# Second MLP product phase: the residual accumulator split into two tiles, pools placed on other sides, and the loads, operand differences and last stores rescheduled

A Trainium2 kernel in Tile, reviewed for correctness before it was run.

## The reference

~~~python
import jax, jax.numpy as jnp
from jax import lax
import numpy as np
D_MODEL = 1024
BATCH = 1
SEQ = 1024
DEPTH = 1
GRID_W = 64
D_MIX = 2 * D_MODEL
SSM_HEADS = 16
SSM_HEAD_DIM = 64
D_SSM = SSM_HEADS * SSM_HEAD_DIM
SSM_GROUPS = 2
HEADS_PER_GROUP = SSM_HEADS // SSM_GROUPS
D_STATE = 128
D_CONV = 5
CHUNK = 128
CONV_DIM = D_SSM + 2 * SSM_GROUPS * D_STATE
NA_HEADS = 16
NA_HEAD_DIM = 64
D_NA = NA_HEADS * NA_HEAD_DIM
NA_MAX_ROWS = 8
NA_COLS = 16
D_FF = 4 * D_MODEL
PROJ_DIM = D_SSM + CONV_DIM + 2 * SSM_HEADS + 3 * D_NA
EPS = 1e-5
kernel_name = "hymba_ssd_natten_sqrelu_block"
def rmsnorm(x, w):
    xf = x.astype(jnp.float32)
    y = xf * lax.rsqrt(jnp.mean(xf * xf, axis=-1, keepdims=True) + EPS)
    return (y * w.astype(jnp.float32)).astype(x.dtype)
def depthwise_conv_centred(u, w, b):
    pad_l = (D_CONV - 1) // 2
    out = lax.conv_general_dilated(
        u, w.astype(u.dtype)[:, None, :], window_strides=(1,),
        padding=[(pad_l, D_CONV - 1 - pad_l)],
        dimension_numbers=("NWC", "WIO", "NWC"),
        feature_group_count=u.shape[-1])
    return out + b.astype(u.dtype)
def ssd_chunked(xdt, log_a, b_mat, c_mat):
    bsz, t = xdt.shape[:2]
    nc = t // CHUNK
    xc = xdt.astype(jnp.float32).reshape(bsz, nc, CHUNK, SSM_GROUPS, HEADS_PER_GROUP, SSM_HEAD_DIM)
    ac = log_a.astype(jnp.float32).reshape(bsz, nc, CHUNK, SSM_GROUPS, HEADS_PER_GROUP)
    bc = b_mat.astype(jnp.float32).reshape(bsz, nc, CHUNK, SSM_GROUPS, D_STATE)
    cc = c_mat.astype(jnp.float32).reshape(bsz, nc, CHUNK, SSM_GROUPS, D_STATE)
    a_cum = jnp.cumsum(ac, axis=2)
    seg = a_cum[:, :, :, None] - a_cum[:, :, None, :]
    lower = jnp.tril(jnp.ones((CHUNK, CHUNK), dtype=bool))[None, None, :, :, None, None]
    decay = jnp.exp(jnp.where(lower, seg, -jnp.inf))
    cb = jnp.einsum("bclgn,bcsgn->bclsg", cc, bc)
    y_diag = jnp.einsum("bclsge,bcsgep->bclgep", cb[..., None] * decay, xc)
    decay_to_end = jnp.exp(a_cum[:, :, -1:] - a_cum)
    chunk_states = jnp.einsum("bclgn,bclgep->bcgepn", bc, xc * decay_to_end[..., None])
    chunk_decay = jnp.exp(a_cum[:, :, -1])
    def step(h, inp):
        s_c, d_c = inp
        return d_c[..., None, None] * h + s_c, h
    h0 = jnp.zeros((bsz, SSM_GROUPS, HEADS_PER_GROUP, SSM_HEAD_DIM, D_STATE), jnp.float32)
    _, h_in = lax.scan(step, h0, (jnp.moveaxis(chunk_states, 1, 0), jnp.moveaxis(chunk_decay, 1, 0)))
    h_in = jnp.moveaxis(h_in, 0, 1)
    y_off = jnp.einsum("bclgn,bcgepn->bclgep", cc, h_in) * jnp.exp(a_cum)[..., None]
    return (y_diag + y_off).reshape(bsz, t, SSM_GROUPS, HEADS_PER_GROUP, SSM_HEAD_DIM)
def ssd_mixer(z, xbc, dt_raw, conv_w, conv_b, dt_bias_f, dt_bias_b, a_log_f, a_log_b, d_skip, norm_w):
    bsz, t, _ = xbc.shape
    xbc = jax.nn.silu(depthwise_conv_centred(xbc, conv_w, conv_b))
    xs, b_mat, c_mat = jnp.split(xbc, [D_SSM, D_SSM + SSM_GROUPS * D_STATE], axis=-1)
    xs = xs.astype(jnp.float32).reshape(bsz, t, SSM_GROUPS, HEADS_PER_GROUP, SSM_HEAD_DIM)
    b_mat = b_mat.reshape(bsz, t, SSM_GROUPS, D_STATE)
    c_mat = c_mat.reshape(bsz, t, SSM_GROUPS, D_STATE)
    dt_f_raw, dt_b_raw = jnp.split(dt_raw.astype(jnp.float32), 2, axis=-1)
    dt_f = jax.nn.softplus(dt_f_raw + dt_bias_f.astype(jnp.float32)).reshape(bsz, t, SSM_GROUPS, HEADS_PER_GROUP)
    dt_b = jax.nn.softplus(dt_b_raw + dt_bias_b.astype(jnp.float32)).reshape(bsz, t, SSM_GROUPS, HEADS_PER_GROUP)
    a_f = -jnp.exp(a_log_f.astype(jnp.float32)).reshape(SSM_GROUPS, HEADS_PER_GROUP)
    a_b = -jnp.exp(a_log_b.astype(jnp.float32)).reshape(SSM_GROUPS, HEADS_PER_GROUP)
    flip = lambda u: jnp.flip(u, axis=1)
    y_f = ssd_chunked(xs * dt_f[..., None], dt_f * a_f, b_mat, c_mat)
    y_b = flip(ssd_chunked(flip(xs * dt_b[..., None]), flip(dt_b * a_b), flip(b_mat), flip(c_mat)))
    y = y_f + y_b + d_skip.astype(jnp.float32).reshape(SSM_GROUPS, HEADS_PER_GROUP)[..., None] * xs
    gw = D_SSM // SSM_GROUPS
    g = y.reshape(bsz, t, SSM_GROUPS, gw) * jax.nn.silu(z.astype(jnp.float32)).reshape(bsz, t, SSM_GROUPS, gw)
    g = g * lax.rsqrt(jnp.mean(g * g, axis=-1, keepdims=True) + EPS)
    g = g * norm_w.astype(jnp.float32).reshape(SSM_GROUPS, gw)
    return g.reshape(bsz, t, D_SSM).astype(z.dtype)
def neighbourhood_attention(q, k, v, q_norm_w, k_norm_w, rpb):
    bsz, t, _ = q.shape
    rows = t // GRID_W
    kh = min(NA_MAX_ROWS, rows)
    q = rmsnorm(q.reshape(bsz, t, NA_HEADS, NA_HEAD_DIM), q_norm_w) * (NA_HEAD_DIM ** -0.5)
    k = rmsnorm(k.reshape(bsz, t, NA_HEADS, NA_HEAD_DIM), k_norm_w)
    qg = q.reshape(bsz, rows, GRID_W, NA_HEADS, NA_HEAD_DIM)
    kg = k.reshape(bsz, rows, GRID_W, NA_HEADS, NA_HEAD_DIM)
    vg = v.reshape(bsz, rows, GRID_W, NA_HEADS, NA_HEAD_DIM)
    col = jnp.arange(GRID_W)
    c0 = jnp.clip(col - NA_COLS // 2, 0, GRID_W - NA_COLS)
    col_win = c0[:, None] + jnp.arange(NA_COLS)
    col_rel = col_win - col[:, None] + (NA_COLS - 1)
    def row_block(i):
        r0 = jnp.clip(i - kh // 2, 0, rows - kh)
        q_i = lax.dynamic_index_in_dim(qg, i, axis=1, keepdims=False)
        k_rows = lax.dynamic_slice_in_dim(kg, r0, kh, axis=1)
        v_rows = lax.dynamic_slice_in_dim(vg, r0, kh, axis=1)
        k_win = k_rows[:, :, col_win]
        v_win = v_rows[:, :, col_win]
        row_rel = r0 + jnp.arange(kh) - i + (NA_MAX_ROWS - 1)
        bias = rpb[:, row_rel[None, :, None], col_rel[:, None, :]]
        s = jnp.einsum("bjhd,bajchd->bhjac", q_i, k_win).astype(jnp.float32) + bias.astype(jnp.float32)[None]
        p = jax.nn.softmax(s.reshape(bsz, NA_HEADS, GRID_W, kh * NA_COLS), axis=-1)
        p = p.reshape(bsz, NA_HEADS, GRID_W, kh, NA_COLS).astype(v.dtype)
        return jnp.einsum("bhjac,bajchd->bjhd", p, v_win)
    out = lax.map(row_block, jnp.arange(rows))
    return jnp.moveaxis(out, 0, 1).reshape(bsz, t, D_NA)
def hybrid_layer(x, norm_mix_w, w_in, conv_w, conv_b, dt_bias_fwd, dt_bias_bwd, a_log_fwd, a_log_bwd,
                 d_skip, ssm_norm_w, q_norm_w, k_norm_w, rel_pos_bias, w_out, norm_mlp_w, w_mlp_in, w_mlp_out):
    h = rmsnorm(x, norm_mix_w)
    proj = h @ w_in
    offs = np.cumsum([D_SSM, CONV_DIM, 2 * SSM_HEADS, D_NA, D_NA]).tolist()
    z, xbc, dt_raw, q, k, v = jnp.split(proj, offs, axis=-1)
    y_ssm = ssd_mixer(z, xbc, dt_raw, conv_w, conv_b, dt_bias_fwd, dt_bias_bwd,
                      a_log_fwd, a_log_bwd, d_skip, ssm_norm_w)
    y_na = neighbourhood_attention(q, k, v, q_norm_w, k_norm_w, rel_pos_bias)
    x = x + jnp.concatenate([y_ssm, y_na.astype(y_ssm.dtype)], axis=-1) @ w_out
    h = rmsnorm(x, norm_mlp_w)
    return x + jnp.square(jax.nn.relu(h @ w_mlp_in)) @ w_mlp_out
def setup_inputs(seed: int = 0) -> dict:
    key = jax.random.key(seed)
    ks = jax.random.split(key, 20)
    f32 = jnp.float32
    L = DEPTH
    nrm = lambda k, shape, s: jax.random.normal(k, shape, f32) * s
    dt0 = jnp.exp(jax.random.uniform(ks[4], (L, 2, SSM_HEADS), f32, np.log(1e-3), np.log(1e-1)))
    dt_bias = dt0 + jnp.log(-jnp.expm1(-dt0))
    a_log = jnp.log(jax.random.uniform(ks[5], (L, 2, SSM_HEADS), f32, 1.0, 16.0))
    return {
        "x": jax.random.normal(ks[0], (BATCH, SEQ, D_MODEL), f32),
        "norm_mix_w": 1.0 + nrm(ks[1], (L, D_MODEL), 0.02),
        "w_in": nrm(ks[2], (L, D_MODEL, PROJ_DIM), D_MODEL ** -0.5),
        "conv_w": nrm(ks[3], (L, D_CONV, CONV_DIM), D_CONV ** -0.5),
        "conv_b": nrm(ks[6], (L, CONV_DIM), 0.02),
        "dt_bias_fwd": dt_bias[:, 0],
        "dt_bias_bwd": dt_bias[:, 1],
        "a_log_fwd": a_log[:, 0],
        "a_log_bwd": a_log[:, 1],
        "d_skip": 1.0 + nrm(ks[7], (L, SSM_HEADS), 0.02),
        "ssm_norm_w": 1.0 + nrm(ks[8], (L, D_SSM), 0.02),
        "q_norm_w": 1.0 + nrm(ks[9], (L, NA_HEAD_DIM), 0.02),
        "k_norm_w": 1.0 + nrm(ks[10], (L, NA_HEAD_DIM), 0.02),
        "rel_pos_bias": nrm(ks[11], (L, NA_HEADS, 2 * NA_MAX_ROWS - 1, 2 * NA_COLS - 1), 0.1),
        "w_out": nrm(ks[12], (L, D_MIX, D_MODEL), D_MIX ** -0.5),
        "norm_mlp_w": 1.0 + nrm(ks[13], (L, D_MODEL), 0.02),
        "w_mlp_in": nrm(ks[14], (L, D_MODEL, D_FF), D_MODEL ** -0.5),
        "w_mlp_out": nrm(ks[15], (L, D_FF, D_MODEL), D_FF ** -0.5),
    }
def reference(x, norm_mix_w, w_in, conv_w, conv_b, dt_bias_fwd, dt_bias_bwd, a_log_fwd, a_log_bwd,
              d_skip, ssm_norm_w, q_norm_w, k_norm_w, rel_pos_bias, w_out, norm_mlp_w, w_mlp_in, w_mlp_out):
    for layer in range(DEPTH):
        x = hybrid_layer(x, norm_mix_w[layer], w_in[layer], conv_w[layer], conv_b[layer],
                         dt_bias_fwd[layer], dt_bias_bwd[layer], a_log_fwd[layer], a_log_bwd[layer],
                         d_skip[layer], ssm_norm_w[layer], q_norm_w[layer], k_norm_w[layer],
                         rel_pos_bias[layer], w_out[layer], norm_mlp_w[layer],
                         w_mlp_in[layer], w_mlp_out[layer])
    return x
_drawn_inputs = setup_inputs
def setup_inputs(seed=0):
    import zlib
    import numpy as np
    out = dict(_drawn_inputs(seed))
    spreads = {}
    factors = {'norm_mix_w': 2.885,
     'conv_b': 2.881,
     'd_skip': 8.0,
     'ssm_norm_w': 5.012,
     'q_norm_w': 8.0,
     'k_norm_w': 8.0,
     'rel_pos_bias': 6.867,
     'norm_mlp_w': 3.349}
    for name, (base, spread) in spreads.items():
        noise = np.random.default_rng([zlib.crc32(name.encode()), seed]).standard_normal(out[name].shape)
        drawn = base * np.exp(spread * noise) if base else spread * noise
        out[name] = __import__('jax').numpy.asarray(drawn.astype(out[name].dtype))
    for name, factor in factors.items():
        out[name] = (out[name] * factor).astype(out[name].dtype)
    return out
~~~

## The kernel before

This version passed the check below.

Parts that the change does not touch are left out, as marked.

~~~python
from contextlib import ExitStack
import numpy as np
import concourse.bass as bass
import concourse.tile as tile
from concourse import mybir
from concourse._compat import with_exitstack
F32 = mybir.dt.float32
F32R = mybir.dt.float32r
BF16 = mybir.dt.bfloat16
I32 = mybir.dt.int32
AF = mybir.ActivationFunctionType
ALU = mybir.AluOpType
PSUM = bass.MemoryType.PSUM
DRAM = bass.MemoryType.DRAM
P = 128
T = 1024
D = 1024
NT = T // P
KD = D // P
PROJ = 5664
OFF_Z, OFF_X, OFF_DT, OFF_Q, OFF_K, OFF_V = 0, 1024, 2560, 2592, 3616, 4640
DFF = 4096
EPS = 1e-5
NEG = -1.0e30
HD = 64
# ... lines 26 to 72 left out
):
    nc = tc.nc
    mul, add, sub = ALU.mult, ALU.add, ALU.subtract
    cp = ctx.enter_context(tc.tile_pool(name="cp", bufs=1))
    wp = ctx.enter_context(tc.tile_pool(name="wp", bufs=1))
    ps = ctx.enter_context(tc.tile_pool(name="ps", bufs=1, space=PSUM))
    dr = ctx.enter_context(tc.tile_pool(name="dr", bufs=1, space=DRAM))
    phase = {}
    def enter_phase(ph, i, mm, extra):
        phase["ps"] = ph.enter_context(
            tc.tile_pool(name=f"ps{i}", bufs=1, space=PSUM, reuse_waits="tile")
# ... lines 84 to 89 left out
        if extra:
            wx = ph.enter_context(tc.tile_pool(name=f"wx{i}", bufs=1, reuse_waits="tile"))
            phase["w"] += [wx] * extra
            phase["r"] += [wx]
    def ps_mm(name="mm"):
        return phase["ps"].tile([P, 512], F32, tag="mm", name=name, bufs=phase["mm"])
    def ps_tp(name="tp"):
        return ps.tile([P, 512], F32, tag="tp", name=name, bufs=2)
    def ps_s(name="s"):
        return ps.tile([P, 512], F32, tag="s", name=name, bufs=2)
    def ps_v(name="v"):
        return phase["ps"].tile([P, 512], F32, tag="v", name=name, bufs=phase["v"])
    q_dr = dr.tile([8, 4, HD, T], F32, name="q_dr")
    k_dr = dr.tile([2, 2, 4, P, T], F32, name="k_dr")
    v_dr = dr.tile([NT, P, 16, 2, HD], F32, name="v_dr")
    sz_dr = dr.tile([NT, P, D], F32, name="sz_dr")
    xs_dr = dr.tile([NT, P, D], F32, name="xs_dr")
    y1_dr = dr.tile([NT, P, D], F32, name="y1_dr")
    y_dr = dr.tile([NT, P, D], F32, name="y_dr")
    na_dr = dr.tile([NT, P, D], F32, name="na_dr")
    cum_dr = dr.tile([2, P, P], F32, name="cum_dr")
    t2_dr = dr.tile([16, 16, 8, 384], F32, name="t2_dr")
    t1_dr = dr.tile([16, 8, 31, 24], F32, name="t1_dr")
    ident = cp.tile([P, P], F32, name="ident")
    half = cp.tile([P, 8], F32, name="half")
    nc.gpsimd.memset(half, -0.5)
    def load_w(view, lo_eng, n=1024):
# ... lines 117 to 120 left out
        raw = rpool.tile(
            [P, 1024], F32, tag="wraw", name="wraw", bufs=phase["r"].count(rpool)
        )
        hi = pool.tile([P, 1024], F32R, tag="wh", name="wh", bufs=nb)
        lo = pool.tile([P, 1024], F32R, tag="wl", name="wl", bufs=nb)
# ... lines 126 to 155 left out
    def split_from_psum(hi, lo, src, scalar=None):
        if scalar is None:
            nc.scalar.activation(hi, src, AF.Copy)
            nc.vector.tensor_tensor(lo, src, hi.bitcast(F32), op=sub)
        else:
            nc.scalar.activation(hi, src, AF.Copy, scale=scalar)
            nc.vector.scalar_tensor_tensor(
# ... lines 163 to 169 left out
    def inv_rms(pool, ss, n, width, tag):
        r = pool.tile([P, width], F32, tag=tag, name=tag, bufs=2)
        nc.gpsimd.tensor_scalar(r, ss, 1.0 / n, EPS, op0=mul, op1=add)
        nc.gpsimd.tensor_tensor(r, r, half[:, 0:width], op=ALU.pow)
        return r
    def transpose_split(th, tl, t, hn):
        for g in range(2):
            pt = (ps_tp if g else ps_s)("ptn")
            for j in range(4):
                k = 4 * g + j
# ... lines 180 to 182 left out
            dst = (slice(None), slice(4 * g, 4 * g + 4), slice(t * P, (t + 1) * P))
            split_from_psum(th[dst], tl[dst], pt.rearrange("p (j t) -> p j t", j=4))
    with ExitStack() as ph:
        enter_phase(ph, 1, 3, 1)
        hp = ph.enter_context(tc.tile_pool(name="hp", bufs=1))
        hTh = hp.tile([P, KD, T], F32R, name="hTh")
        hTl = hp.tile([P, KD, T], F32R, name="hTl")
        sp = ph.enter_context(tc.tile_pool(name="sp", bufs=1, side="right"))
        bT = sp.tile([P, 2, T], F32, name="bT")
        cT = sp.tile([P, 2, T], F32, name="cT")
        bNh = sp.tile([P, NT, 2, P], F32R, name="bNh")
        bNl = sp.tile([P, NT, 2, P], F32R, name="bNl")
        acum = sp.tile([P, 2, NT, 16], F32, name="acum")
        c1 = sp.tile([P, 2, NT, 16], F32, name="c1")
        e1 = sp.tile([P, 2, NT, 16], F32, name="e1")
        ed = sp.tile([P, 2, NT, 16], F32, name="ed")
        wd = sp.tile([P, 2, NT, 16], F32, name="wd")
        dt = sp.tile([P, 2, NT, 16], F32, name="dt")
        rcol = cp.tile([P, NT], F32, name="rcol")
        with ExitStack() as p0:
            xp = p0.enter_context(tc.tile_pool(name="xp", bufs=2, side="right", reuse_waits="tile"))
            wb = xp.tile([P, D], F32, name="wb", bufs=1)
            ssq = xp.tile([P, NT], F32, name="ssq", bufs=1)
# ... lines 206 to 212 left out
            for t in range(NT):
                xt = xp.tile([P, D], F32, tag="xt", name="xt", bufs=6)
                xts.append(xt)
                hn = xp.tile([P, D], F32, tag="hn", name="hn", bufs=2)
                eng = nc.gpsimd if t in (2, 5) else nc.vector
                for h in range(2):
                    s = slice(h * 512, (h + 1) * 512)
# ... lines 220 to 242 left out
        prow = sp.tile([82, P], F32, name="prow", bufs=1)
# ... lines 244 to 251 left out
        pcol = cp.tile([P, 82], F32, name="pcol")
# ... lines 253 to 256 left out
        cst = sp.tile([P, 3, P], F32, name="cst")
        nc.sync.dma_start(cst, cst_d[:, P:].rearrange("p (a f) -> p a f", a=3))
        tri_f, tri_b, ones = (cst[:, i] for i in range(3))
        lmask = sp.tile([P, P], I32, name="lmask")
        nc.sync.dma_start(lmask, lmask_d)
        dsk = sp.tile([P, 16], F32, name="dsk")
# ... lines 263 to 268 left out
        with ExitStack() as p1:
            qp = p1.enter_context(tc.tile_pool(name="qp", bufs=2, side="right", reuse_waits="tile"))
            rrow = qp.tile([P, T], F32, name="rrow", bufs=1)
            for h in range(2):
                dg = qp.tile([P, 4, P], F32, tag="dg", name="dg", bufs=1)
# ... lines 274 to 282 left out
            def decays():
                wraw = qp.tile([P, KD, 32], F32, tag="smxr", name="wraw", bufs=1)
# ... lines 285 to 287 left out
                wdt = qp.tile([P, KD, 2, 32], F32R, tag="xn", name="wdt")
# ... lines 289 to 292 left out
                dtT = qp.tile([P, T], F32, tag="acc", name="dtT")
# ... lines 294 to 316 left out
                bias = qp.tile([P, 2, 16], F32, name="bias", bufs=1)
                nega = qp.tile([P, 2, 16], F32, name="nega", bufs=1)
# ... lines 319 to 323 left out
                def tmp(name):
                    return qp.tile(sm, F32, tag="sm" + name, name=name, bufs=1)
# ... lines 326 to 339 left out
                nc.vector.tensor_scalar(nega, nega, -1.0, None, op0=mul)
                tt = tmp("tt")
                nc.vector.tensor_scalar(tt, u, 2.0, None, op0=add)
                nc.vector.reciprocal(tt, tt)
                nc.vector.tensor_tensor(tt, tt, u, op=mul)
                t2 = tmp("t2")
                nc.vector.tensor_tensor(t2, tt, tt, op=mul)
                pl = tmp("pl")
                nc.vector.tensor_scalar(pl, t2, 1.0 / 17, None, op0=mul)
                for n in (15, 13, 11, 9, 7, 5, 3):
                    nc.vector.scalar_tensor_tensor(pl, pl, 1.0 / n, t2, op0=add, op1=mul)
                nc.vector.scalar_tensor_tensor(pl, pl, 1.0, tt, op0=add, op1=mul)
                nc.vector.tensor_scalar(xr, xr, 0.0, None, op0=ALU.max)
                nc.vector.scalar_tensor_tensor(dt, pl, 2.0, xr, op0=mul, op1=add)
# ... lines 354 to 372 left out
                cum = qp.tile([P, 256], F32, name="cum", bufs=1)
# ... lines 374 to 376 left out
            def xbc(fts):
                todo = []
                for ft in fts:
                    eng = nc.gpsimd if ft > 7 else nc.vector
                    get = early.get(ft) or load_w_col(w_in[0], OFF_X + ft * P, P, eng)
                    ub = qp.tile([P, T + 4], F32, tag="ub", name="ub")
# ... lines 383 to 397 left out
            def conv(ft, ub):
                def tap(k):
                    return pcol[:, k * 12 + ft : k * 12 + ft + 1]
                acc = qp.tile([P, T], F32, tag="acc", name="acc")
                nc.scalar.activation(
                    acc,
                    ub[:, 0:T],
                    AF.Identity,
# ... lines 406 to 408 left out
                for k in range(1, 5):
                    nc.vector.scalar_tensor_tensor(
                        acc, ub[:, k : k + T], tap(k), acc, op0=mul, op1=add
                    )
                dst = acc if ft < 8 else (bT, cT)[(ft - 8) // 2][:, ft % 2, :]
                nc.scalar.activation(dst, acc, AF.Silu)
                if ft >= 10:
                    return
                xn = qp.tile([P, NT, P], F32, tag="xn", name="xn") if ft < 8 else None
                for g in range(2):
# ... lines 419 to 427 left out
                    if ft < 8:
                        nc.scalar.copy(xn[:, 4 * g : 4 * g + 4, :], pv)
                    else:
                        s = (slice(None), slice(4 * g, 4 * g + 4), ft - 8)
                        split_from_psum(bNh[s], bNl[s], pv)
# ... lines 433 to 445 left out
            for g in range(2):
                get = load_w_nat(w_in[0], 0, KD, OFF_Z + 512 * g, nc.vector)
                for t in range(NT):
# ... lines 449 to 452 left out
                    zs = qp.tile([P, 512], F32, tag="zs", name="zs")
# ... lines 454 to 459 left out
        with ExitStack() as p2:
            qp = p2.enter_context(tc.tile_pool(name="qs", bufs=2, side="right", reuse_waits="tile"))
            zt = qp.tile([P, 192], F32, tag="y1", name="zt")
# ... lines 463 to 475 left out
            def decay_state(d, c, g, xw):
                prev = st[d][g]
                pS = ps_s("pS")
                xh = qp.tile([P, 512], F32R, tag="xh", name="xh", bufs=1)
                xl = qp.tile([P, 512], F32R, tag="xl", name="xl", bufs=1)
                nc.scalar.activation(xh, xw, AF.Copy)
                nc.vector.tensor_tensor(xl, xw, xh.bitcast(F32), op=sub)
                mm3(pS, bNh[:, c, g, :], bNl[:, c, g, :], xh, xl, True, True)
                new = prev and prev[0]
                if prev is None:
                    new = qp.tile([P, 512], F32, tag=f"st{d}{g}", name="st", bufs=1)
                    nc.vector.tensor_copy(new, pS)
                else:
                    dec = ed[:, d, c, 8 * g : 8 * g + 8]
                    nc.gpsimd.tensor_tensor(h8(new), h8(new), hb(dec), op=mul)
                    nc.vector.tensor_tensor(new, new, pS, op=add)
                sh = qp.tile([P, 512], F32R, tag=f"sh{g}", name="sh", bufs=1)
                sl = qp.tile([P, 512], F32R, tag=f"sl{g}", name="sl", bufs=1)
# ... lines 494 to 496 left out
            def carried(d, c, g):
                py = ps_s("py")
                ct = cT[:, g, c * P : (c + 1) * P]
                ch = qp.tile([P, P], F32R, tag="ch", name="ch", bufs=2)
                cl = qp.tile([P, P], F32R, tag="cl", name="cl", bufs=2)
# ... lines 502 to 504 left out
                yo = qp.tile([P, 512], F32, tag="yo", name="yo", bufs=1)
# ... lines 506 to 508 left out
            def gated(y1, c, g):
                gs = slice(g * 512, (g + 1) * 512)
                sz = qp.tile([P, 512], F32, tag="sz", name="sz")
                nc.sync.dma_start(sz, sz_dr[c, :, gs])
                nc.vector.tensor_tensor(y1, y1, sz, op=mul)
                ss = qp.tile([P, 1], F32, tag="ss", name="ss")
# ... lines 515 to 518 left out
            def backward(c, g):
                hs = slice(8 * g, 8 * g + 8)
                cs = slice(c * P, (c + 1) * P)
                xs = qp.tile([P, 512], F32, tag="xs", name="xs")
# ... lines 523 to 529 left out
                cd = qp.tile([P, 1], F32, tag="cd", name="cd")
# ... lines 531 to 533 left out
                cf = qp.tile([P, 8], F32, tag="cf", name="cf")
# ... lines 535 to 538 left out
                for q in range(2):
                    h0 = 8 * g + 4 * q
                    rb = qp.tile([P, 2, 4, P], F32, tag="rb", name="rb", bufs=2)
                    r0 = c * 16 + h0
                    nc.sync.dma_start(
                        rb.rearrange("p d h s -> p d (h s)"),
                        cum_dr[:, r0 : r0 + 4, :]
                        .rearrange("d h s -> d (h s)")
                        .partition_broadcast(P),
                    )
                    for d in range(2):
                        nc.gpsimd.tensor_tensor(
                            rb[:, d],
                            rb[:, d],
                            c1[:, d, c, h0 : h0 + 4].unsqueeze(2).broadcast_to([P, 4, P]),
                            op=sub,
                        )
                    nc.vector.copy_predicated(
                        rb[:, 0],
                        lmask.unsqueeze(1).broadcast_to([P, 4, P]),
                        rb[:, 1],
                    )
                    nc.scalar.activation(rb[:, 0], rb[:, 0], AF.Exp)
                    gm = rb[:, 0]
                    nc.vector.tensor_tensor(
                        gm, rb[:, 0], cb.unsqueeze(1).broadcast_to([P, 4, P]), op=mul
                    )
                    for j in range(4):
# ... lines 567 to 574 left out
                y1 = qp.tile([P, 512], F32, tag="y1", name="y1")
# ... lines 576 to 582 left out
                else:
                    if c > 0:
                        yf = qp.tile([P, 512], F32, tag="yo", name="yf", bufs=1)
# ... lines 586 to 588 left out
                if c > 0:
                    xw = qp.tile([P, 512], F32, tag="xw", name="xw", bufs=1)
                    nc.gpsimd.tensor_tensor(h8(xw), h8(xs), hb(wd[:, 1, c, hs]), op=mul)
                    decay_state(1, c, g, xw)
            def forward(c, g):
# ... lines 594 to 599 left out
                if c >= NT // 2:
                    y1 = qp.tile([P, 512], F32, tag="y1", name="y1")
# ... lines 602 to 604 left out
                if c < NT - 1:
                    xs = qp.tile([P, 512], F32, tag="xs", name="xs")
                    nc.sync.dma_start(xs, xs_dr[c, :, gs])
                    xw = qp.tile([P, 512], F32, tag="xw", name="xw", bufs=1)
# ... lines 609 to 622 left out
            def normed_split(pt, rt, w):
                qn = hp.tile([P, 512], F32, tag="qn", name="qn", bufs=2)
                nc.scalar.activation(qn, pt, AF.Square, scale=rt)
                ss = hp.tile([P, 8], F32, tag="sq", name="sq", bufs=2)
# ... lines 627 to 635 left out
                hl = hp.tile([P, 2, 512], F32R, tag="hl", name="hl", bufs=2)
                split_from_psum(hl[:, 0], hl[:, 1], tp, w)
                return hl.bitcast(F32).rearrange("f a (p t) -> f a p t", p=4)
            for g in range(2):
# ... lines 640 to 657 left out
                for b, pt, rt in qkv_proj(OFF_V, g):
                    hl = hp.tile([P, 8, 2, HD], F32R, tag="hl", name="hl", bufs=2)
                    split_from_psum(hl[:, :, 0], hl[:, :, 1], h8(pt), rt)
                    nc.scalar.dma_start(v_dr[b, :, 8 * g : 8 * g + 8], hl.bitcast(F32))
    ORD = (1, 2, 6, 5, 7, 3, 4)
# ... lines 663 to 666 left out
    def ring_tile(key, pools, tags, dts):
# ... lines 668 to 670 left out
        return [
            pool.tile([P, 1024], d, tag=t, name=t, bufs=pools.count(pool))
# ... lines 673 to 677 left out
    x2_dr = dr.tile([NT, P, D], F32, name="x2_dr")
    act_dr = [dr.tile([7, P, 4, 512], F32, name=f"act_dr{i}") for i in range(4)]
    x2s = ExitStack()
    x2p = x2s.enter_context(tc.tile_pool(name="x2p", bufs=1, reuse_waits="tile"))
    x2 = x2p.tile([P, NT, D], F32, name="x2")
    b0s = ExitStack()
    with ExitStack() as ph:
        enter_phase(ph, 2, 2, 0)
        b0 = b0s.enter_context(
            tc.tile_pool(name="b0", bufs=2, side="right", reuse_waits="tile")
        )
        pa = ExitStack()
        yp, cb, yt, b1, ap = (
            pa.enter_context(
                tc.tile_pool(name=n, bufs=2, side="right", reuse_waits="tile")
# ... lines 693 to 695 left out
        nam = cb.tile([P, 7 * P], F32, name="nam", bufs=1)
# ... lines 697 to 700 left out
        def w_out_part(part, yt):
            for f in range(4 * part + len(yt), 4 * part + 4):
                yl = yp.tile([P, T], F32R, tag="yl", name="yl", bufs=4)
                yh = yp.tile([P, T], F32R, tag="yh", name="yh", bufs=4)
                yf = yl.bitcast(F32)
                if f < 8:
# ... lines 707 to 719 left out
                    for h in range(2):
# ... lines 721 to 723 left out
                        )
                else:
                    nc.sync.dma_start(yf, na_dr[f - 8])
                    split_na(yh, yl, yf, nc.gpsimd)
# ... lines 728 to 745 left out
        def fill(n=1):
            while filler and n:
                try:
                    next(filler[0])
# ... lines 750 to 752 left out
        def load_qkv(p):
            bp = (b0, b1)[p % 2]
            q = bp.tile([P, 2, T], F32R, tag="q", name="q", bufs=1)
            nc.sync.dma_start(q.bitcast(F32), q_dr[p].rearrange("(h a) d t -> (a d) h t", h=2))
            k = bp.tile([P, 2, T], F32R, tag="k", name="k", bufs=1)
# ... lines 758 to 761 left out
            kl = bp.tile([P, 2 - p % 2, T], F32R, tag="kl", name="kl", bufs=1)[:, 0]
            nc.sync.dma_start(kl.bitcast(F32), k_dr[p // 4, 1, p % 4])
            v = bp.tile([P, NT, 2, P], F32R, tag="v", name="v", bufs=1)
# ... lines 765 to 770 left out
        def bias_for(h):
            if h % 2 == 0:
                raw = cb.tile([P, 2, 384], F32, tag="braw", name="braw", bufs=1)
# ... lines 774 to 777 left out
            mb = cb.tile([P, 7 * P], F32, tag="mb", name="mb")
# ... lines 779 to 788 left out
        pth = ap.tile([P, NT, 3, P], F32R, name="pth", bufs=1)
        ptl = ap.tile([P, NT, 3, P], F32R, name="ptl", bufs=1)
        def attend(hh, mb, q, k, kl, v, yT):
            hp = slice(HD * hh, HD * hh + HD)
            nmx = ap.tile([P, 8], F32, tag="nmx", name="nmx")
            den = ap.tile([P, 8], F32, tag="den", name="den")
            pv = [ps_v("pv0"), None]
            def weigh(g):
                b0, b1 = max(g - 1, 0), min(g + 2, NT)
                for i in range(2):
# ... lines 799 to 801 left out
                    first, last = g == 3 * i, g == 4 + 3 * i
                    if first and i:
                        pv[1] = ps_v("pv1")
                    for pt in (pth, ptl):
                        pvm = nc.tensor.matmul(
                            pv[i][:, (c0 - 4 * i) * P : (c1 - 4 * i) * P],
                            lhsT=v[:, g, hh],
                            rhs=pt[:, g, c0 - g + 1 : c1 - g + 1, :],
                            start=first and pt is pth,
                            stop=last and pt is ptl,
                            skip_group_check=True,
                        )
# ... lines 814 to 820 left out
            for b in range(NT):
                g0, g1 = max(b - 1, 0), min(b + 2, NT)
                m = g1 - g0
                n = m * P
                o = (3 if b == 0 else 5 if b == NT - 1 else 0) * P
                qs, ks = slice(b * P, (b + 1) * P), slice(g0 * P, g1 * P)
                pt = ps_s("psc")
# ... lines 828 to 833 left out
                pr = ap.tile([P, 384], F32, tag="pr", name="pr", bufs=5)
# ... lines 835 to 878 left out
        for p in range(8):
            q, k, kl, v = load_qkv(p)
            if p == 7:
                for j, tag in enumerate(("q", "k", "v")):
                    hl = b0.tile([P, 2, T], F32R, tag=tag, name="hl", bufs=1)
# ... lines 884 to 887 left out
            yT = yt.tile([P, T], F32, tag="yT", name="yT", bufs=1)
# ... lines 889 to 892 left out
            else:
                hl = b0.tile([P, 2, T], F32R, tag="kl", name="hl", bufs=1)
# ... lines 895 to 902 left out
        wq, hA = (
            b0s.enter_context(tc.tile_pool(name=n, bufs=1, side="right", reuse_waits="tile"))
# ... lines 905 to 907 left out
        def hc_tile(i, n):
            if i in (5, 6):
                tag = {(6, 0): "q", (6, 1): "k", (5, 0): "v", (5, 1): "kl"}[i, n]
                return b0.tile([P, 4, 512], F32R, tag=tag, name=f"h{i}", bufs=1)
            return hA.tile([P, 4, 512], F32R, tag=f"h{i}{n}", name=f"h{i}")
        def side_pair(i, n):
            t = hA.tile([P, 2, 1024], F32R, tag=f"h{i}{n}", name="wside")
# ... lines 915 to 917 left out
        np_ = ph.enter_context(tc.tile_pool(name="np", bufs=2, reuse_waits="tile"))
        wb = np_.tile([P, D], F32, name="wb2", bufs=1)
        nc.sync.dma_start(wb, norm_mlp_w.partition_broadcast(P)[:, 0, :])
        h1 = []
        for k2 in range(2):
            raw = wp.tile([P, 1024], F32, tag="wraw", name="wraw", bufs=2)
# ... lines 924 to 932 left out
            return h1[k // 2][0][:, s], h1[k // 2][1][:, s]
        def turned(src, i, t, tag):
            pt = tag("ptn")
            for j in range(4):
                nc.tensor.transpose(pt[:, j * P : (j + 1) * P], src[:, j * P : (j + 1) * P], ident)
            s = (slice(None), slice(None), slice(t * P, t * P + P))
            split_from_psum(hc[i][0][s], hc[i][1][s], pt.rearrange("p (j t) -> p j t", j=4))
        def factors(t):
            if t < 4:
                turned(x2[:, t, 0:512], 1, t, ps_tp)
                turned(x2[:, t, 512:1024], 2, t, ps_s)
                return
            u, v = x2[:, t - 4, :], x2[:, t, :]
            turned(v[:, 512:1024], 3, t - 4, ps_tp)
            for o, p, q in (
                (u[:, 0:512], v[:, 0:512], u[:, 0:512]),
                (v[:, 0:512], v[:, 512:1024], v[:, 0:512]),
                (v[:, 512:1024], v[:, 512:1024], u[:, 0:512]),
                (u[:, 512:1024], u[:, 512:1024], v[:, 512:1024]),
            ):
                nc.vector.tensor_tensor(o, p, q, op=sub)
        before = None
        for t in (0, 4, 1, 5, 2, 6, 3, 7):
            xt = x2[:, t, :]
            for h, get in enumerate((get0, get1)):
                pt = ps_mm("po")
                s = slice(t * P, (t + 1) * P)
                for k in range(4):
                    yh, yl = last[k]
                    mm3(pt, yh[:, s], yl[:, s], *get(k), k == 0, k == 3)
                d = xt[:, h * 512 : (h + 1) * 512]
                nc.vector.tensor_tensor(d, d, pt, op=add)
            nc.sync.dma_start(x2_dr[t], xt)
            jk = np_.tile([P, D], BF16, tag="jk", name="jk", bufs=1)
            ss = np_.tile([P, 1], F32, tag="ss", name="ss")
            nc.scalar.activation(jk, xt, AF.Square, accum_out=ss)
            r = inv_rms(np_, ss, D, 1, "r0")
            nc.vector.scalar_tensor_tensor(xt, xt, r, wb, op0=mul, op1=mul)
            if before is not None:
                factors(before)
            before = t
    raws, hls = [wp] * 2 + [wq] * 6, [wp] * 3
    def raw_tile():
        return ring_tile("raw", raws, ("wraw",), (F32,))[0]
    def w_split(src, eng):
        hl = ring_tile("hl", hls, ("wh", "wl"), (F32R, F32R))
        split_to(hl, src, eng)
        return hl
    with ExitStack() as ph:
        phase["ps"] = ph.enter_context(
            tc.tile_pool(name="ps3", bufs=1, space=PSUM, reuse_waits="tile")
        )
        phase["mm"] = 4
        hq = None
        def t_factor(i):
            hc[i] = [hc_tile(i, n) for n in range(2)]
            for t in range(4):
                u, v = x2[:, t, :], x2[:, t + 4, :]
                src = {6: v[:, 512:1024], 5: u[:, 0:512], 7: v[:, 0:512], 4: u[:, 512:1024]}[i]
                turned(src, i, t, ps_s)
        class Block:
            def __init__(self, fb):
                self.fb = fb
                self.a = {}
                self.load("11")
                self.X = [ps_mm("px1") for _ in range(2)]
                self.w = {}
            def load(self, *names):
                for n in names:
                    if n in self.a:
                        continue
                    kh, fh = int(n[1]) - 1, int(n[0]) - 1
                    self.a[n] = raw_tile()
                    c0 = self.fb * 512 + fh * 256
                    nc.sync.dma_start(
                        self.a[n].rearrange("p (k f) -> p k f", k=4),
                        w_mlp_in[0][kh * 512 : (kh + 1) * 512, c0 : c0 + 256].rearrange(
                            "(k p) f -> p k f", p=P
                        ),
                    )
            def split(self, i, hl=None):
                a = self.a
                if i != 1:
                    self.load("12", "21", "22")
                if i == 6:
                    a["s1"], a["s2"] = raw_tile(), raw_tile()
                    nc.vector.tensor_tensor(a["s1"], a["21"], a["22"], op=add)
                    nc.vector.tensor_tensor(a["s2"], a["s1"], a["11"], op=sub)
                    nc.vector.tensor_tensor(a["21"], a["11"], a["21"], op=sub)
                elif i == 3:
                    nc.vector.tensor_tensor(a["12"], a["12"], a["s2"], op=sub)
                src = a[{1: "11", 2: "12", 3: "12", 4: "22", 5: "s1", 6: "s2", 7: "21"}[i]]
                if hl is None:
                    self.w[i] = w_split(src, nc.gpsimd)
                else:
                    split_to(hl, src, nc.gpsimd)
                    self.w[i] = hl
            def product(self, i):
                if i == 2:
                    self.Y = [ps_tp("py1") for _ in range(2)]
                elif i == 5:
                    self.Y = [ps_s("pz1") for _ in range(2)]
                self.to = self.X if i in (1, 6, 7, 4) else self.Y
                wh, wl = self.w[i]
                hh, hl = hc[i]
                for j in range(2):
                    for k in range(4):
                        s = slice(k * 256 + j * P, k * 256 + j * P + P)
                        chain(
                            self.to[j], wh[:, s], wl[:, s], hh[:, k], hl[:, k],
                            i in (1, 2, 5) and k == 0, k == 3,
                        )
            def tiles(self):
                cA, cB, sA, sB = (
                    hq.tile([P, 2, 2, 512], F32, tag="q", name="cq", bufs=4) for _ in range(4)
                )
                self.c = {1: cA[:, 0], 2: cA[:, 1], 3: cB[:, 0], 4: cB[:, 1]}
                self.s = sA[:, 0], sA[:, 1], sB[:, 0]
            def store(self, i, src):
                nc.sync.dma_start(
                    act_dr[self.fb // 2][i - 1, :, 2 * (self.fb % 2) : 2 * (self.fb % 2) + 2, :],
                    src,
                )
            def sums(self, i):
                c11, c12, c21, c22 = (self.c[n] for n in (1, 2, 3, 4))
                for j, pt in enumerate(self.to):
                    if i in (1, 6, 5):
                        nc.scalar.copy({1: c11, 6: c12, 5: c22}[i][:, j], pt)
                    elif i == 4:
                        nc.scalar.activation(c21[:, j], pt, AF.Relu)
                    else:
                        c = {2: c11, 7: c22, 3: c12}[i][:, j]
                        nc.vector.tensor_tensor(c, c, pt, op=add)
                c = {2: c11, 7: c22, 3: c12, 4: c21}.get(i)
                if c is None:
                    return
                if i != 4:
                    nc.scalar.activation(c, c, AF.Relu)
                nc.scalar.activation(c, c, AF.Square)
                s1, s2, s4 = self.s
                if i == 2:
                    self.store(1, c11)
                elif i == 7:
                    self.store(4, c22)
                elif i == 3:
                    nc.vector.tensor_tensor(s1, c12, c22, op=add)
                    self.store(5, s1)
                    nc.vector.tensor_tensor(s2, s1, c11, op=sub)
                    self.store(6, s2)
                    nc.vector.tensor_tensor(c12, c11, c12, op=sub)
                    self.store(7, c12)
                elif i == 4:
                    self.store(2, c21)
                    nc.vector.tensor_tensor(s4, c21, s2, op=sub)
                    self.store(3, s4)
        k0 = Block(0)
        k0.split(1)
        k0.split(2, side_pair(4, 0))
        factors(3)
        k0.product(1)
        factors(7)
        k0.load("12", "21", "22")
        t_factor(6)
        k0.product(2)
        k1 = Block(1)
        k1.split(1, side_pair(4, 1))
        t_factor(5)
        t_factor(7)
        k1.product(1)
        t_factor(4)
        x2s.close()
        hq = ph.enter_context(tc.tile_pool(name="hq", bufs=1, reuse_waits="tile"))
        for fb in range(8):
            kb = (k0, k1)[fb] if fb < 2 else Block(fb)
            kb.load("12", "21", "22")
            kb.tiles()
            for i in ORD:
                if i not in kb.w:
                    kb.split(i)
                if not (i == 1 and fb < 2 or i == 2 and fb == 0):
                    kb.product(i)
                elif i == 1:
                    kb.to = kb.X
                else:
                    kb.to = kb.Y
                kb.sums(i)
    b0s.close()
    with ExitStack() as ph:
        phase["ps"] = ph.enter_context(
            tc.tile_pool(name="ps4", bufs=1, space=PSUM, reuse_waits="tile")
        )
        xa, wy, ar_, a1, a3, a2, ra = (
            ph.enter_context(tc.tile_pool(name=n, bufs=1, side="right", reuse_waits="tile"))
            for n in ("xa", "wy", "ar", "a1", "a3", "a2", "ra")
        )
        rb = ph.enter_context(tc.tile_pool(name="rb", bufs=1, reuse_waits="tile"))
        acc = xa.tile([P, NT, D], F32, name="acc")
        hls[:] = [wy] * 3 + [wp] * 3
        ring["hl"] = ring["raw"] = 0
        raw_a = [wp] * 2 + [ra] * 4
        raw_b = [rb] * 8
        ahl = [a1] * 2 + [a2] * 2 + [a3] * 2
        ring["rb"] = ring["ahl"] = 0
        def raw_of(n):
            if n in ("11", "21"):
                return ring_tile("raw", raw_a, ("wraw",), (F32,))[0]
            return ring_tile("rb", raw_b, ("wraw",), (F32,))[0]
        def a_split(fb, i, u):
            ar = ar_.tile([P, 1024], F32, tag="ar", name="ar", bufs=4)
            nc.sync.dma_start(
                ar.rearrange("p (a t) -> p a t", a=2), act_dr[fb][i - 1, :, 2 * u : 2 * u + 2, :]
            )
            pool = ahl[ring["ahl"] % 6]
            ring["ahl"] += 1
            t = pool.tile([P, 2, 1024], F32R, tag="ahl", name="ahl", bufs=2)
            split_to((t[:, 0], t[:, 1]), ar, nc.vector)
            return t[:, 0], t[:, 1]
        for fb in range(4):
            bq = []
            for u in range(2):
                bq.append({n: raw_of(n) for n in ("11", "21", "12", "22")})
            for n in ("11", "21", "12", "22"):
                for u in range(2):
                    r0 = (2 * fb + u) * 512 + (int(n[0]) - 1) * 256
                    d0 = (int(n[1]) - 1) * 512
                    nc.sync.dma_start(
                        bq[u][n].rearrange("p (a d) -> p a d", a=2),
                        w_mlp_out[0][r0 : r0 + 256, d0 : d0 + 512].rearrange(
                            "(a p) d -> p a d", p=P
                        ),
                    )
            X = [ps_mm("px2") for _ in range(4)]
            Y = [ps_tp("py2"), ps_tp("py2"), ps_s("py2"), ps_s("py2")]
            if fb == 0:
                for t in range(NT):
                    nc.sync.dma_start(acc[:, t, :], x2_dr[t])
            for i in ORD:
                wa = []
                for u in range(2):
                    q = bq[u]
                    if i == 6:
                        q["t1"], q["t2"] = raw_of("t1"), raw_of("t2")
                        nc.vector.tensor_tensor(q["t1"], q["12"], q["11"], op=sub)
                        nc.vector.tensor_tensor(q["t2"], q["22"], q["t1"], op=sub)
                        nc.vector.tensor_tensor(q["12"], q["22"], q["12"], op=sub)
                    elif i == 4:
                        nc.vector.tensor_tensor(q["21"], q["21"], q["t2"], op=sub)
                    src = q[{1: "11", 2: "21", 3: "22", 4: "21", 5: "t1", 6: "t2", 7: "12"}[i]]
                    wa.append((a_split(fb, i, u), w_split(src, nc.gpsimd)))
                if i == 5:
                    Y = [ps_tp("pz2"), ps_tp("pz2"), ps_s("pz2"), ps_s("pz2")]
                for t in range(4):
                    pt = (X if i in (1, 6, 7, 4) else Y)[t]
                    ts = slice(t * P, t * P + P)
                    for u in range(2):
                        (ah, al), (wh, wl) = wa[u]
                        for a in range(2):
                            s = slice(a * 512 + t * P, a * 512 + t * P + P)
                            d = slice(a * 512, a * 512 + 512)
                            chain(
                                pt, ah[:, s], al[:, s], wh[:, d], wl[:, d],
                                i in (1, 2, 5) and u + a == 0, u + a == 2,
                            )
                    th, dh = {1: (0, 0), 2: (0, 0), 6: (0, 1), 3: (0, 1), 5: (1, 1), 7: (1, 1), 4: (1, 0)}[i]
                    tt = 4 * th + t
                    d = acc[:, tt, dh * 512 : (dh + 1) * 512]
                    nc.vector.tensor_tensor(d, d, pt, op=add)
                    if fb == 3 and i in (2, 7, 3, 4):
                        nc.sync.dma_start(
                            out[0, tt * P : (tt + 1) * P, dh * 512 : (dh + 1) * 512], d
                        )
_INS = [
    "x",
    "norm_mix_w",
    "w_in",
    "conv_w",
    "conv_b",
    "dt_bias_fwd",
    "dt_bias_bwd",
    "a_log_fwd",
    "a_log_bwd",
    "d_skip",
    "ssm_norm_w",
    "q_norm_w",
    "k_norm_w",
    "rel_pos_bias",
    "w_out",
    "norm_mlp_w",
    "w_mlp_in",
    "w_mlp_out",
]
def kernel(**inputs):
    import concourse.bacc as bacc
    from concourse.bass_utils import run_bass_kernel_spmd
    nc = bacc.Bacc("TRN2", target_bir_lowering=False, num_devices=1)
    arrays, args = {}, []
    given = [(f"in_{n}_dram", np.ascontiguousarray(inputs[n])) for n in _INS]
    shaped = zip(("cst_dram", "lmask_dram", "namask_dram"), shape_constants())
    for name, a in given + list(shaped):
        arrays[name] = a
        args.append(
            nc.dram_tensor(name, a.shape, mybir.dt.from_np(a.dtype), kind="ExternalInput").ap()
        )
    args.append(nc.dram_tensor("out_0_dram", (1, T, D), F32, kind="ExternalOutput").ap())
    with tile.TileContext(nc, schedule_with_timeline_sim=True) as tc:
        hymba_block(tc, *args)
    r = run_bass_kernel_spmd(nc, [arrays], core_ids=[0])
    return r.results[0]["out_0_dram"]
~~~

## The change

The change tries to shorten the hand-over from the first MLP product to the second. The 32 KiB residual accumulator becomes two 16 KiB halves in pools `x0` and `x1`, and `rb` and `a3` change sides, so that early weight and activation loads fall on memory that the previous phase frees first. The residual rows are loaded inside the product loop, close to the products that use them, instead of ahead of it. The `22 - 12` difference moves to product 7, its only consumer, and the last block's activation stores go out on the scalar queue.

~~~diff
--- before.py
+++ after.py
@@ -1048,9 +1048,9 @@
                 )
                 self.c = {1: cA[:, 0], 2: cA[:, 1], 3: cB[:, 0], 4: cB[:, 1]}
                 self.s = sA[:, 0], sA[:, 1], sB[:, 0]
             def store(self, i, src):
-                nc.sync.dma_start(
+                (nc.scalar if self.fb == 7 else nc.sync).dma_start(
                     act_dr[self.fb // 2][i - 1, :, 2 * (self.fb % 2) : 2 * (self.fb % 2) + 2, :],
                     src,
                 )
             def sums(self, i):
@@ -1120,14 +1120,16 @@
     with ExitStack() as ph:
         phase["ps"] = ph.enter_context(
             tc.tile_pool(name="ps4", bufs=1, space=PSUM, reuse_waits="tile")
         )
-        xa, wy, ar_, a1, a3, a2, ra = (
+        rb, wy, ar_, a1, a2, ra, x0 = (
             ph.enter_context(tc.tile_pool(name=n, bufs=1, side="right", reuse_waits="tile"))
-            for n in ("xa", "wy", "ar", "a1", "a3", "a2", "ra")
+            for n in ("rb", "wy", "ar", "a1", "a2", "ra", "x0")
         )
-        rb = ph.enter_context(tc.tile_pool(name="rb", bufs=1, reuse_waits="tile"))
-        acc = xa.tile([P, NT, D], F32, name="acc")
+        x1, a3 = (
+            ph.enter_context(tc.tile_pool(name=n, bufs=1, reuse_waits="tile")) for n in ("x1", "a3")
+        )
+        acc = [p.tile([P, NT // 2, D], F32, name="acc") for p in (x0, x1)]
         hls[:] = [wy] * 3 + [wp] * 3
         ring["hl"] = ring["raw"] = 0
         raw_a = [wp] * 2 + [ra] * 4
         raw_b = [rb] * 8
@@ -1162,19 +1164,20 @@
                         ),
                     )
             X = [ps_mm("px2") for _ in range(4)]
             Y = [ps_tp("py2"), ps_tp("py2"), ps_s("py2"), ps_s("py2")]
-            if fb == 0:
-                for t in range(NT):
-                    nc.sync.dma_start(acc[:, t, :], x2_dr[t])
             for i in ORD:
+                if fb == 0 and i in (6, 5):
+                    for t in range(4):
+                        nc.sync.dma_start(acc[i == 5][:, t, :], x2_dr[4 * (i == 5) + t])
                 wa = []
                 for u in range(2):
                     q = bq[u]
                     if i == 6:
                         q["t1"], q["t2"] = raw_of("t1"), raw_of("t2")
                         nc.vector.tensor_tensor(q["t1"], q["12"], q["11"], op=sub)
                         nc.vector.tensor_tensor(q["t2"], q["22"], q["t1"], op=sub)
+                    elif i == 7:
                         nc.vector.tensor_tensor(q["12"], q["22"], q["12"], op=sub)
                     elif i == 4:
                         nc.vector.tensor_tensor(q["21"], q["21"], q["t2"], op=sub)
                     src = q[{1: "11", 2: "21", 3: "22", 4: "21", 5: "t1", 6: "t2", 7: "12"}[i]]
@@ -1194,9 +1197,9 @@
                                 i in (1, 2, 5) and u + a == 0, u + a == 2,
                             )
                     th, dh = {1: (0, 0), 2: (0, 0), 6: (0, 1), 3: (0, 1), 5: (1, 1), 7: (1, 1), 4: (1, 0)}[i]
                     tt = 4 * th + t
-                    d = acc[:, tt, dh * 512 : (dh + 1) * 512]
+                    d = acc[th][:, t, dh * 512 : (dh + 1) * 512]
                     nc.vector.tensor_tensor(d, d, pt, op=add)
                     if fb == 3 and i in (2, 7, 3, 4):
                         nc.sync.dma_start(
                             out[0, tt * P : (tt + 1) * P, dh * 512 : (dh + 1) * 512], d
~~~

## The check

The check is the build for the chip, then a run in the instruction-level simulator with its race detector on. The run must end, and the outputs must be finite and agree with the reference within bounds. The ways it can end:

A. it passes
B. a data race: two accesses to the same memory (SBUF, PSUM or DRAM) that nothing orders, a PSUM bank conflict among them
C. a semaphore race: a wait that different increments can meet, or an increment or clear that is not ordered with a wait and can change what the wait sees
D. deadlock or hang: instructions wait on each other for ever, whether the build finds the cycle, the simulator stops, or the run times out
E. NaN or inf turns up in an output or on the way
F. wrong values: finite, but they differ from the reference by more than the check allows
G. a read of memory that was never written or still holds another tile's data, or an access out of bounds
H. the build refuses the kernel: no space, an operand or instruction that the hardware rules do not allow, or a check of the builder such as low-precision accumulation
I. the chip stops the program with an error

## The review, before the run

**Accumulator halves (least trust).** `acc[0]` holds row tiles 0–3 and `acc[1]` holds 4–7. Before, all eight loads from `x2_dr` stood ahead of `for i in ORD`. Now they sit inside it, under `if fb == 0 and i in (6, 5)`. Trip `i == 6` fills `acc[0]` and trip `i == 5` fills `acc[1]`.

`ORD` is `(1, 2, 6, 5, 7, 3, 4)`. The add at the end of each trip has no condition: `nc.vector.tensor_tensor(d, d, pt, op=add)` with `d = acc[th][:, t, dh * 512 : (dh + 1) * 512]`. Tracing `fb == 0`:

- `i = 1`: `(th, dh) = (0, 0)`. It reads and writes `acc[0][:, t, 0:512]` for t = 0..3, and nothing has been loaded yet.
- `i = 2`: `(0, 0)` again, still before any load.
- `i = 6`: the DMA fills all of `acc[0]`, then the add goes to `(0, 1)`.
- `i = 5`: the DMA fills `acc[1]`, then the add goes to `(1, 1)`. Trips 7, 3 and 4 follow it, so this half is in time.

The first four adds therefore read an accumulator that no instruction has written. The first write of that tile is the same add that reads it. Tile's dependency tracking keeps the traced order, so the later DMA cannot move ahead of the adds. It waits for them and then overwrites them.

The bytes under `x0` are not fresh. The right-hand pools ahead of it take 32 (`rb`) + 24 (`wy`) + 16 (`ar`) + 16 (`a1`) + 16 (`a2`) + 16 (`ra`) = 120 KiB, so `x0` covers 120–136 KiB of the right stack. In the preceding phase `b0` took about 32 KiB, `wq` 24 KiB and `hA` 80 KiB, so this range last held `hA` factors. The simulator refuses most reads of bytes that still belong to an earlier tile.

Even with harmless bytes there, the load at `i = 6` would erase products 1 and 2 of block 0 from the top-left quarter of the output. No schedule makes this version correct.

**Space.** Right side before: 32 (`xa`) + 24 + 16 + 16 + 16 + 16 + 16 = 136 KiB. Now it is 136 KiB with `rb` and `x0`. Left side before: 32 KiB of `rb`; now 16 + 16 for `x1` and `a3`. Nothing grows.

**Slots.** `rb` gives eight `wraw` slots and one `fb` takes `12`, `22`, `t1`, `t2` for two `u`, which is eight. `raw_a` has six for four tiles per `fb`. The `ahl` rotation over `a1`, `a2`, `a3` is unchanged. No new cycle is seen.

**Difference moved to `i == 7`.** `t1` and `t2` are made at 6 from the unmodified `12`, `11` and `22`. Trip 5 only reads `t1`. At 7, `22` is still intact and `12` becomes `22 - 12`, the operand product 7 needs. Trip 3 reads `22`, and trip 4 uses `t2`. Safe.

**Stores of block 7 on `nc.scalar`.** They are plain HWDGE copies. The source tiles and `act_dr[3]` are tracked by Tile, which makes the semaphores for the reader in `a_split(3, ...)`. Safe.

**PSUM.** Start flags stay `i in (1, 2, 5) and u + a == 0`, and the X and Y tile order is unchanged. Safe.

**Output.** `tt = 4 * th + t` matches the half and row, and the stores still follow the last add of each quarter. Indexing with `i == 5` as 0 or 1 is valid.

Chances: A 2%, B 1%, C 1%, D 3%, E 8%, F 5%, G 76%, H 3%, I 1%.

Forecast: G

## The result

The version read memory that it had not written, or went out of bounds.

~~~text
RuntimeError: Attempt to read data for sbuf tensor acc_11397 (id: 1316) accessed memory that's potentially conflicting with
  - h1_8796 (line 912, id: 1083)
~~~

## The repair

A later version passed the same check. Against the failing version:

~~~diff
--- before.py
+++ after.py
@@ -1160,34 +1160,35 @@
                     nc.sync.dma_start(
                         bq[u][n].rearrange("p (a d) -> p a d", a=2),
                         w_mlp_out[0][r0 : r0 + 256, d0 : d0 + 512].rearrange(
                             "(a p) d -> p a d", p=P
                         ),
                     )
             X = [ps_mm("px2") for _ in range(4)]
             Y = [ps_tp("py2"), ps_tp("py2"), ps_s("py2"), ps_s("py2")]
             for i in ORD:
-                if fb == 0 and i in (6, 5):
-                    for t in range(4):
-                        nc.sync.dma_start(acc[i == 5][:, t, :], x2_dr[4 * (i == 5) + t])
                 wa = []
                 for u in range(2):
                     q = bq[u]
                     if i == 6:
                         q["t1"], q["t2"] = raw_of("t1"), raw_of("t2")
                         nc.vector.tensor_tensor(q["t1"], q["12"], q["11"], op=sub)
                         nc.vector.tensor_tensor(q["t2"], q["22"], q["t1"], op=sub)
                     elif i == 7:
                         nc.vector.tensor_tensor(q["12"], q["22"], q["12"], op=sub)
                     elif i == 4:
                         nc.vector.tensor_tensor(q["21"], q["21"], q["t2"], op=sub)
                     src = q[{1: "11", 2: "21", 3: "22", 4: "21", 5: "t1", 6: "t2", 7: "12"}[i]]
                     wa.append((a_split(fb, i, u), w_split(src, nc.gpsimd)))
+                if fb == 0 and i in (1, 6):
+                    h = i == 6
+                    for t in range(4):
+                        nc.sync.dma_start(acc[h][:, t, :], x2_dr[4 * h + t])
                 if i == 5:
                     Y = [ps_tp("pz2"), ps_tp("pz2"), ps_s("pz2"), ps_s("pz2")]
                 for t in range(4):
                     pt = (X if i in (1, 6, 7, 4) else Y)[t]
                     ts = slice(t * P, t * P + P)
                     for u in range(2):
                         (ah, al), (wh, wl) = wa[u]
                         for a in range(2):
                             s = slice(a * 512 + t * P, a * 512 + t * P + P)
~~~

## Which parts matter

Each of these was run through the same check:

- only the part of the repair at lines 1169 to 1171 (from `if fb == 0 and i in (6, 5):`) of the failing version: read memory that it had not written, or went out of bounds, as before
- only the part of the repair at lines 1185 to 1185 (from `if i == 5:`) of the failing version: gave wrong values ("output 0 (1, 1024, 1024): relative error 2.365e-01 (under 2e-2 is asked for); farthest at (0, 143, 112): 6.963264465332031 for 43.181556701660156")

## Why

**The fault.** The residual rows reach `acc[0]` two trips too late. The failing version loads them inside the product loop:

`if fb == 0 and i in (6, 5):`
`nc.sync.dma_start(acc[i == 5][:, t, :], x2_dr[4 * (i == 5) + t])`

`ORD` is `(1, 2, 6, 5, 7, 3, 4)`, so trip 6 comes third. `acc[0]` is filled there and `acc[1]` in the fourth trip. The add at the end of every trip has no condition: `nc.vector.tensor_tensor(d, d, pt, op=add)`, with `d = acc[th][:, t, dh * 512 : (dh + 1) * 512]`. The `th, dh` table gives `(0, 0)` for i = 1 and for i = 2.

For `fb == 0` the traced order is therefore:

1. Trips 1 and 2 make eight adds, t = 0..3 each, that read and write `acc[0]`. No load has filled it.
2. Trip 6 loads all of `acc[0]` from `x2_dr`, then adds to `(0, 1)`.
3. Trip 5 loads `acc[1]`, then adds to `(1, 1)`. This half is in time.

In the version before, all eight loads stood ahead of `for i in ORD`.

**The message.** The first add reads `d` before any write has given these bytes to `acc`, so they still belong to an earlier tile. The tool names that tile as `h1_8796 (line 912, ...)`. Counting from `def hc_tile(i, n):` at 908, line 912 is `return hA.tile([P, 4, 512], F32R, tag=f"h{i}{n}", name=f"h{i}")`. The holder is a factor tile of the previous phase, in the right-side pool `hA`. Both halves are named `acc`, so the name does not tell them apart. Code order does: `acc[1]` is first touched by its DMA write, so the refused read is of `acc[0]`.

**A second harm in the same lines.** The trip 6 load overwrites the sums of products 1 and 2 of block 0 in rows 0–511, columns 0–511.

**The repair.** It has two parts, and the runs show that both are needed.

- The added lines under `if fb == 0 and i in (1, 6):` load `acc[0]` in trip 1, ahead of its first add, and `acc[1]` in trip 6, ahead of trip 5. Run alone, with the old loads still present, they removed the refused read and gave wrong values. The farthest point is `(0, 143, 112)`: row tile 1, column below 512, so inside the quarter that the old trip 6 load erases. The second load of `acc[1]`, at the head of trip 5, does no damage, because nothing has been added to that half yet.
- The deletion of the old loads removes that overwrite. Run alone it leaves `acc` with no load at all, and the read is refused as before.

Together they cure the fault and do not merely silence the check: each half is loaded once, before its first add.

Placing the new loads after the `wa` splits, and `acc[1]` in trip 6 and not trip 5, is not what makes the values right by this trace. A smaller change, loading `acc[0]` at i = 1 and leaving `acc[1]` at i = 5, should pass too (not run). The pool sides, the `22 - 12` difference at i = 7 and the block 7 stores on `nc.scalar` are left unchanged by the repair, which passed, so they are not the fault.

**Not settled.** Which of the two `h1` tiles is meant, and the exact addresses, since parts of the pool code are left out.

## On a chip

By the code, a chip would give finite but wrong output: the early adds use leftover bytes, and the load in trip 6 then replaces them together with products 1 and 2 of block 0 in the top-left quarter. The run with only the added loads shows the same loss in the simulator, with relative error 2.365e-01; no run on a chip is shown.

## The review in hindsight

The review named the fault and its letter. The deciding step was tracing `ORD` against the `th, dh` table for `fb == 0`, which led to "The first four adds therefore read an accumulator that no instruction has written." It did not stop at the load lines, whose condition looks matched to products 6 and 5, but asked which trip first touches each half.

Its placement of `x0`, "this range last held `hA` factors", agrees with the tool, which names an `h1` tile of that pool.

It also said that "the load at `i = 6` would erase products 1 and 2 of block 0 from the top-left quarter of the output." The run with only the added loads bears this out: the farthest element, row 143 and column 112, lies in that quarter. No real flaw is seen in the argument.

## What to carry to other kernels

When the initial load of an accumulator moves into a loop, list for each piece the trip of its load and the trip of its first add, in the order the loop really runs. Here `ORD` starts 1, 2, 6, and products 1 and 2 already add to the half that was loaded at 6. Check also that no load of a piece follows an add to it: with the early loads added but the late ones kept, the refused read went away and wrong values took its place.
